# A change to a kernel

A Trainium2 kernel in Tile for eight cores. Each change is traced through the code before it is run; then its result is given, and at the end why.

## The inputs

From the reference program:

~~~python
D_MODEL = 1024
BATCH = 1
SEQ = 512
DEPTH = 2
GRID_W = 64
CTX_LEN = 256
HEAD_DIM = 64
GROUP_W = D_MODEL // 4
A_HEADS = GROUP_W // HEAD_DIM
A_KV = A_HEADS // 2
B_HEADS = GROUP_W // HEAD_DIM
B_KV = B_HEADS // 2
F_CH = 64
F_GROUPS = GROUP_W // F_CH
R_HEADS = GROUP_W // HEAD_DIM
MIX_W = 4 * GROUP_W
Q_BLOCK = 128
WINDOW = 128
RET_CHUNK = 128
ROPE_THETA = 10000.0
FF_DIM = -(-8 * D_MODEL // (3 * 256)) * 256
ALPHA = (2.0 * DEPTH) ** 0.25
BETA = (8.0 * DEPTH) ** -0.25
NORM_EPS = 1e-6
NEG_INF = -1e30
F32 = jnp.float32
SPLITS = (A_HEADS * HEAD_DIM, A_KV * HEAD_DIM, A_KV * HEAD_DIM,
          B_HEADS * HEAD_DIM, B_KV * HEAD_DIM, B_KV * HEAD_DIM,
          F_GROUPS * F_CH,
          GROUP_W, GROUP_W, GROUP_W, GROUP_W)
SPLIT_IDX = tuple(int(i) for i in np.cumsum(SPLITS)[:-1])
IN_W = sum(SPLITS)
kernel_name = 'hybrid_parallel_group_dit_block'
_drawn_inputs = setup_float32
def setup_float32(seed: int = 0) -> dict:
    key = jax.random.key(0)
    ks = jax.random.split(key, 20)
    D = D_MODEL
    def nrm(k, shape, s):
        return jax.random.normal(k, shape, F32) * s
    gamma0 = 1.0 - 2.0 ** (-5.0 - jnp.arange(R_HEADS, dtype=F32))
    decay_logit = jnp.log(gamma0 / (1.0 - gamma0))
    return {
        'x': nrm(ks[0], (BATCH, SEQ, D), 1.0),
        'c': nrm(ks[1], (BATCH, D), 1.0),
        'ctx': nrm(ks[2], (BATCH, CTX_LEN, D), 1.0),
        'c_ctx': nrm(ks[3], (D,), 1.0),
        'w_mod': nrm(ks[4], (DEPTH, D, 6 * D), 0.5 * D ** -0.5),
        'b_mod': nrm(ks[5], (DEPTH, 6 * D), 0.02),
        'w_in': nrm(ks[6], (DEPTH, D, IN_W), D ** -0.5),
        'a_q_norm': 1.0 + nrm(ks[7], (DEPTH, HEAD_DIM), 0.02),
        'a_k_norm': 1.0 + nrm(ks[8], (DEPTH, HEAD_DIM), 0.02),
        'b_sink': nrm(ks[9], (DEPTH, B_HEADS), 0.5),
        'f_mix': nrm(ks[10], (DEPTH, F_GROUPS, F_CH, F_CH), F_CH ** -0.5),
        'r_decay': decay_logit[None, None, :] + nrm(ks[11], (DEPTH, 2, R_HEADS), 0.05),
        'r_gn_w': 1.0 + nrm(ks[12], (DEPTH, GROUP_W), 0.02),
        'w_out': nrm(ks[13], (DEPTH, MIX_W, D), BETA * MIX_W ** -0.5),
        'ln1_w': 1.0 + nrm(ks[14], (DEPTH, D), 0.02),
        'ln1_b': nrm(ks[15], (DEPTH, D), 0.02),
        'w_gate_up': nrm(ks[16], (DEPTH, D, 2 * FF_DIM), D ** -0.5),
        'w_down': nrm(ks[17], (DEPTH, FF_DIM, D), BETA * FF_DIM ** -0.5),
        'ln2_w': 1.0 + nrm(ks[18], (DEPTH, D), 0.02),
        'ln2_b': nrm(ks[19], (DEPTH, D), 0.02),
    }
def setup_float32(seed=0):
    import zlib
    import numpy as np
    out = dict(_drawn_inputs(seed))
    spreads = {}
    factors = {'ctx': 3.921,
     'c_ctx': 2.954,
     'b_mod': 5.306,
     'a_q_norm': 33.922,
     'a_k_norm': 29.09,
     'b_sink': 25.64,
     'r_gn_w': 51.831}
    for name, (base, spread) in spreads.items():
        noise = np.random.default_rng([zlib.crc32(name.encode()), seed]).standard_normal(out[name].shape)
        drawn = base * np.exp(spread * noise) if base else spread * noise
        out[name] = __import__('jax').numpy.asarray(drawn.astype(out[name].dtype))
    for name, factor in factors.items():
        out[name] = (out[name] * factor).astype(out[name].dtype)
    return out
def setup_inputs():
    return {k: jnp.asarray(v).astype(jnp.bfloat16) for k, v in setup_float32(0).items()}
~~~

## The kernel

This version passes the check below. Parts that the changes do not touch are left out, as marked.

~~~python
import numpy as np
import ml_dtypes
import concourse.bass as bass
from concourse import mybir
BF = mybir.dt.bfloat16
F32 = mybir.dt.float32
F16 = mybir.dt.float16
AF = mybir.ActivationFunctionType
OP = mybir.AluOpType
AX = mybir.AxisListType
GROUPS = [list(range(8))]
D = 1024
# ... lines 13 to 15 left out
EPS = 1e-6
# ... lines 17 to 32 left out
def _tables():
# ... lines 34 to 37 left out
    rope = np.zeros((8, 128, 4, 96), np.float32)
    d = np.arange(128) % 64
    for c in range(8):
# ... lines 41 to 46 left out
        sg = np.where(d % 32 < 16, 1.0, -1.0)[:, None]
# ... lines 48 to 51 left out
        sg = np.where(d < 32, 1.0, -1.0)[:, None]
# ... lines 53 to 59 left out
    ps = np.zeros((128, 128))
# ... lines 61 to 65 left out
    cst = np.stack([eye, pg, ps], 1)
    cc = np.arange(64)
# ... lines 68 to 109 left out
    return dict(rope=rope, cst=cst.astype(bf), chan=chan.astype(bf),
                dist=dist.astype(np.float32), msk2=msk2, km=km.astype(bf), qm=qm.astype(bf), four=four.astype(bf), mask=mask.astype(bf))
def kernel(tc, ins, outs):
# ... lines 113 to 117 left out
    with contextlib.ExitStack() as st:
        cp = st.enter_context(tc.tile_pool(name="cp", bufs=1))
# ... lines 120 to 122 left out
        s1 = st.enter_context(tc.tile_pool(name="s1", bufs=1))
# ... lines 124 to 127 left out
        def b1(shape, dt=F32):
            return p1.tile(shape, dt, name="b1")
        def ot(shape):
            return po.tile(shape, F32, name="ot")
        def b2():
            return p2.tile([128, 2, 512], F32, name="b2")
        def exchange(dst, src, repeat=None, rearrange=None):
            with tc.collective(replica_groups=GROUPS, shared_outs=[dst], sems=1) as cc:
                (recv,) = cc.sems
                kw = {"repeat": repeat} if repeat else {"rearrange": rearrange}
                inc = cc.remote_dma_broadcast_einops(dst, src, remote_sem=recv, **kw)
# ... lines 139 to 152 left out
        cst = cp.tile([128, 3, 128], BF, name="cst")
        nc.sync.dma_start(out=cst[:, 0, :], in_=dt_["cst"][:, 0, :])
        ident = cst[:, 0, :]
        wm0 = wp.tile([128, 6144], BF, name="wmod")
        nc.sync.dma_start(out=wm0[:, 0:2048], in_=ins["w_mod"][0, :, 0:2048])
        xt = ap.tile([96, D], BF, name="sV")
# ... lines 159 to 161 left out
        def gate(dst, src, eng=nc.vector):
            eng.tensor_copy(dst, src)
        def warm(n, rhs):
            t = ot([128, 512])
            for _ in range(n):
                tc.keep_in_program_order(nc.tensor.matmul(t[:], onesD[:], rhs, start=True, stop=True))
# ... lines 168 to 172 left out
        def load_win(l):
            w = wp.tile([128, 8, 2304], BF, name="win")
            src = ins["w_in"][l].rearrange("(k p) n -> p k n", p=128)
            win[l] = w
            return [lambda k=k: nc.sync.dma_start(out=w[:, k, :], in_=src[:, k, :]) for k in range(8)], [w[0:1, k, 0:1] for k in range(8)]
        def load_wout(l):
            w = wp.tile([128, 4, 2, 1024], BF, name="wout")
            src = ins["w_out"][l]
            fs, gs = [], []
            for g, (lo, j) in enumerate(((0, 0), (64, 0), (0, 1), (64, 1))):
                fs.append(lambda g=g, lo=lo, j=j: nc.sync.dma_start(out=w[lo:lo + 64, :, j, :],
                          in_=src[256 * g:256 * g + 256, :].rearrange("(h d) n -> d h n", h=4)))
# ... lines 185 to 187 left out
        def load_wgu(l, src0=None):
            w = wp.tile([128, 8, 2, HC], BF, name="wgu")
            src = ins["w_gate_up"][l].rearrange("(k p) n -> p k n", p=128)
            for j in range(2):
                if src0 is not None:
                    gate(w[0:1, 0, j, 0:1], src0, nc.gpsimd)
                nc.sync.dma_start(out=w[:, :, j, :], in_=src[:, :, bass.ds(pid * HC + j * FF, HC)])
            wgu[l] = w
        def load_wdn(l):
            w = wp.tile([128, 8, 3, 1024], BF, name="wdn")
            src = ins["w_down"][l].rearrange("(r i) n -> i r n", r=8)
            wdn[l] = w
            fs, gs = [], []
            for j in range(3):
                m = min(128, HC - 128 * j)
                for q in range(4):
                    fs.append(lambda j=j, q=q, m=m: nc.sync.dma_start(out=w[0:m, 2 * q:2 * q + 2, j, :], in_=src[128 * j:128 * j + m, 2 * q:2 * q + 2, :]))
                    gs.append(w[0:1, 2 * q, j, 0:1])
            return fs, gs
        four = cp.tile([128, 8, 2, 384], BF, name="four")
        Pb = [cp.tile([128, 1024], BF, name="Pb%d" % i) for i in range(2)]
        PRb = [cp.tile([128, 384], BF, name="PRb%d" % i) for i in range(2)]
        msk2 = cp.tile([96, 2], F32, name="msk2")
        maskb = cp.tile([128, 2, 8 * 96], BF, name="maskb")
        chan = cp.tile([64, 2, 128], BF, name="chan")
        fmx = cp.tile([64, 2, 64], BF, name="fmx")
        prl = cp.tile([64, 128], BF, name="prl")
        rope = cp.tile([128, 4, 96], F32, name="rope")
        rdec = cp.tile([128, 4], BF, name="rdec")
        bsnk = cp.tile([128, 2], BF, name="bsnk")
        def load_rope():
            nc.sync.dma_start(out=rope[:], in_=dt_["rope"][bass.ds(pid, 1), :, :, :].rearrange("o p a t -> (o p) a t"))
            nc.scalar.dma_start(out=cst[:, 1:3, :], in_=dt_["cst"][:, 1:3, :])
        KK = cp.tile([128, 8, 528], BF, name="KK")
        QQ = cp.tile([128, 3, 384], BF, name="QQ")
        es = cp.tile([1, 384], BF, name="es")
        sel = cp.tile([1, 128], BF, name="sel")
        fch = cp.tile([128, 128], BF, name="fch")
# ... lines 226 to 230 left out
        def load_dist():
            nc.sync.dma_start(out=KK[64:66, :, 0:192], in_=dt_["km"][:, :, :])
            nc.sync.dma_start(out=QQ[65:66, 0:2, :], in_=dt_["qm"][:, :, :])
            for i, nm in enumerate(("ln1_w", "ln1_b", "ln2_w", "ln2_b")):
# ... lines 235 to 250 left out
        prb = cp.tile([96, 128], BF, name="prb")
# ... lines 252 to 257 left out
        onesD = cp.tile([128, 128], BF, name="onesD")
        nc.vector.memset(onesD[:], 1.0 / D)
        ones64 = cp.tile([128, 128], BF, name="ones64")
# ... lines 261 to 263 left out
        epst = cp.tile([128, 1], F32, name="epst")
        nc.vector.memset(epst[:], EPS)
        def cols(src, n, name, dt=F32):
            t = cp.tile([128, n], dt, name=name)
            ps = b1([128, n], BF)
            nc.tensor.transpose(ps[:], src, ident[0:n, 0:n])
            nc.vector.tensor_copy(t[:], ps[:])
            return t
        pcc = cols(prc[:], 2, "pcc")
        cv = cp.tile([128, 2], F32, name="cv")
        nc.scalar.activation(cv[:], pcc[:], AF.Exp, scale=-1.0)
        nc.vector.tensor_scalar(cv[:], cv[:], 1.0, None, OP.add)
        nc.vector.reciprocal(cv[:], cv[:])
        cs = cp.tile([128, 2], BF, name="cs")
        nc.vector.tensor_tensor(cs[:], cv[:], pcc[:], OP.mult)
        def mod_send(l, w, a0, a1, tag):
            n = (a1 - a0) * 2
            ps = b1([128, n])
            for a in range(a0, a1):
                nc.tensor.matmul(ps[:, 2 * (a - a0):2 * (a - a0) + 2], w[:, 128 * a:128 * a + 128], cs[:], start=True, stop=True)
            snd = cp.tile([128, n], F32, name="ms" + tag)
            nc.vector.tensor_copy(snd[:], ps[:])
            rcv = ap.tile([128, 8, n], F32, name="hT" if tag == "b" else "rV")
            exchange(rcv[:], snd[:], repeat="R p f -> S p R f")
            return rcv, snd
        mods = [cp.tile([128, 48, 2], F32, name="mod%d" % l) for l in range(2)]
        def mod_finish(l, rcv, a0, a1):
            m = mods[l]
            mf = m[:, a0:a1, :]
            nc.vector.tensor_reduce(mf.rearrange("p a v -> p (a v)"), rcv[:].rearrange("p r f -> p f r"), AX.X, OP.add)
            nc.vector.tensor_tensor(mf, mf, prbT[:, 48 * l + a0:48 * l + a1].unsqueeze(2).to_broadcast([128, a1 - a0, 2]), OP.add)
            for a in (8, 32):
                if a0 <= a < a1:
                    nc.vector.tensor_scalar(m[:, a:a + 8, :], m[:, a:a + 8, :], 1.0, None, OP.add)
# ... lines 298 to 301 left out
        xT = s1.tile([128, 8, 96], BF, name="xb")
        psx = b1([128, 8, 96], BF)
        for k in range(8):
            nc.tensor.transpose(psx[:, k, :], xt[:, 128 * k:128 * k + 128], ident[0:96, 0:96])
# ... lines 306 to 315 left out
        def dec_consts():
            rd = cp.tile([128, 4], F32, name="rd")
            rm = cp.tile([128, 4], F32, name="rm")
# ... lines 319 to 321 left out
            nc.scalar.activation(rd[:], rd[:], AF.Exp, scale=-1.0)
            nc.scalar.activation(rd[:], rd[:], AF.Ln, bias=1.0)
            lg = cp.tile([128, 4], F32, name="lg")
            nc.vector.tensor_tensor(lg[:], rm[:], rd[:], OP.subtract)
            nc.vector.tensor_scalar(lg[:], lg[:], -1e-20, None, OP.min)
            snk = cp.tile([128, 2], F32, name="snk")
            nc.vector.tensor_copy(snk[:], bsnk[:])
            snk8 = cp.tile([128, 2], F32, name="snk8")
            nc.vector.tensor_scalar(snk8[:], snk[:], 8.0, None, OP.mult)
            return lg, snk, snk8
        def make_dec(l, dist):
            dec = cp.tile([96, 8, 384], BF, name="dec")
            for lo, n in ((0, 704), (704, 240)):
                da = s1.tile([96, n], F32, name="z")
                db = ap.tile([96, n], F32, name="xn" if l == 0 else "rV")
                tc.keep_in_program_order(nc.scalar.activation(da[:], dist[:, 0, lo:lo + n], AF.Exp, scale=lg[0:96, 2 * l:2 * l + 1]))
                tc.keep_in_program_order(nc.scalar.activation(db[:], dist[:, 1, lo:lo + n], AF.Exp, scale=lg[0:96, 2 * l + 1:2 * l + 2]))
                if lo == 0:
                    nc.vector.tensor_tensor(da[:], da[:], db[:], OP.add)
                else:
                    tc.keep_in_program_order(nc.gpsimd.tensor_tensor(da[:], da[:], db[:], OP.add))
                a = da[:]
                win_ = lambda s0, n0, s1_, n1: bass.AP(a.tensor, a.offset, [list(a.ap[0]), [s0, n0], [s1_, n1]] if s1_ == 1 else [list(a.ap[0]), [s0, n0], [s1_, 8], [1, n1 // 8]])
                if lo == 0:
                    gm = [s1.tile([96, 704], BF, name=nm) for nm in ("zb", "sq")]
                    for i in range(2):
                        nc.vector.tensor_scalar(gm[i][:], da[:], msk2[:, i:i + 1], None, OP.mult)
                    w4 = [bass.AP(t[:].tensor, t[:].offset, [list(t[:].ap[0]), [32, 8], [sp_, 8], [1, 32]]) for t, sp_ in zip(gm, (32, 64))]
                    nc.vector.tensor_tensor(dec[:, :, 0:256].rearrange("p r (a t) -> p r a t", a=8), w4[0], w4[1], OP.add)
                else:
                    tc.keep_in_program_order(nc.gpsimd.tensor_copy(dec[:, :, 256:384], win_(16, 8, 1, 128)))
            return dec
# ... lines 354 to 359 stand in the diff
                zb = s1.tile([128, 8, T_], BF, name="zb")[:]
            lastb[0] = zb.rearrange("p k t -> p (k t)")[:, 0:512]
            sq = s1.tile([128, 8, T_], BF, name="sq")
            ps = b1([128, 2, T_])
            for hb in range(2):
                sl = slice(4 * hb, 4 * hb + 4)
                if srcb is None:
                    nc.gpsimd.tensor_copy(zb[:, sl], src[:, sl])
                nc.scalar.activation(sq[:, sl], src[:, sl], AF.Square)
            for k in range(8):
                nc.tensor.matmul(ps[:, 0, :], onesD[:], zb[:, k, :], start=(k == 0), stop=(k == 7))
            for k in range(8):
                nc.tensor.matmul(ps[:, 1, :], onesD[:], sq[:, k, :], start=(k == 0), stop=(k == 7))
            return ps
        def lnnorm(src, T_, ps, d=None):
            mu, rs = ps[:, 0, :], s1.tile([128, T_], F32, name="rs")
            ms = s1.tile([128, T_], F32, name="ms")
            if d is None:
                d = s1.tile([128, 8, T_], F32, name="z")
            bc = lambda t: t.unsqueeze(1).to_broadcast([128, 4, T_])
            nc.scalar.activation(ms[:], mu, AF.Square)
            nc.vector.tensor_tensor(rs[:], ps[:, 1, :], ms[:], OP.subtract)
            nc.vector.tensor_scalar(rs[:], rs[:], 0.0, None, OP.max)
            nc.scalar.activation(rs[:], rs[:], AF.Ln, bias=epst[:])
            nc.scalar.activation(rs[:], rs[:], AF.Exp, scale=-0.5)
            for hb in range(2):
                sl = slice(4 * hb, 4 * hb + 4)
                nc.vector.tensor_tensor(d[:, sl], src[:, sl], bc(mu), OP.subtract)
            for hb in range(2):
# ... lines 389 to 397 stand in the diff
                    o = out(k)[:, :, sl]
                    x_ = d[:, k, :].rearrange("p (h t) -> p h t", h=2)[:, :, sl]
                    sc, sh = m[:, 24 * which + 8 + k, v:v + 1], m[:, 24 * which + k, v:v + 1]
                    e = pat[i]
                    i += 1
                    if e == "a":
# ... lines 404 to 415 stand in the diff
                ks = slice(4 * hb, 4 * hb + 4)
# ... lines 417 to 423 stand in the diff
                    nc.vector.scalar_tensor_tensor(z[:, ks], ax[:, ks], ALPHA, z[:, ks], OP.mult, OP.add)
                else:
# ... lines 426 to 442 stand in the diff
            CT = l == 0
            TP = 96 if CT else 64
            parts = tparts(l)
            if l == 0:
                ps0 = lnstats(xT[:], 96, srcb=xT[:])
                warm(12, flat(xT))
                d0 = lnnorm(xT[:], 96, ps0)
# ... lines 450 to 462 stand in the diff
                    tc.keep_in_program_order(nc.vector.tensor_scalar(tab[:, i + s, :], rope[:, s, :], pc[:, c0 + l:c0 + l + 1], None, OP.mult))
            cosK, sinK, cosQ, sinQ = (tab[:, i, :] for i in range(4))
            w = win[l]
# ... lines 466 to 495 stand in the diff
            nc.tensor.matmul(pr[:], ones64[:], sqa[:], start=True, stop=True)
            rsA = s1.tile([128, 3, 96], F32, name="zb")
            rsAf = rsA[:].rearrange("p i t -> p (i t)")
            nc.scalar.activation(rsAf, pr[:], AF.Ln, bias=epst[:])
            nc.scalar.activation(rsAf, rsAf, AF.Exp, scale=-0.5)
            v3 = lambda t, b, a, n: t[:, b, 96 * a:96 * (a + n)].rearrange("p (i t) -> p i t", i=n)
            def rot(groups, perm):
                n = sum(g[0].shape[1] for g in groups)
                xc = sp.tile([128, 4, 96], BF, name="xc")
                xs = sp.tile([128, 4, 96], BF, name="xs")
                o = 0
                for src, ct, st_ in groups:
                    k_ = src.shape[1]
                    bc = lambda t: t.unsqueeze(1).to_broadcast([128, k_, 96])
                    nc.vector.tensor_tensor(xc[:, o:o + k_], src, bc(ct), OP.mult)
                    nc.vector.tensor_tensor(xs[:, o:o + k_], src, bc(st_), OP.mult)
                    o += k_
                pr = b1([128, n, 96])
                nc.tensor.matmul(pr[:], ident, xc[:, 0:n], start=True, stop=False)
# ... lines 515 to 546 stand in the diff
            for s in range(2):
                nc.tensor.matmul(psf[:, s, :], chan[:, s, 64:128], fmx[:, l, :], start=True, stop=True)
            nc.scalar.copy(fch[0:64, :], psf[:].rearrange("p s e -> p (s e)"))
            warm(12, flat(hT))
            if l == 0:
                dec = make_dec(0, dist)
# ... lines 553 to 558 left out
            NQ = 384 if CT else 256
# ... lines 560 to 563 left out
            sM = ap.tile([128, 8, 2, QW], BF, name="sV")
# ... lines 565 to 568 left out
            mxb = s1.tile([128, 6], BF, name="mxb")
            def maxes(gi):
                lo = 64 * gi
                for n in range(nq):
                    mx = sp.tile([128, 1], F32, name="mx")
                    S = b2()
                    q = QQ[:, gi, 128 * n:128 * n + 128]
                    if n < 2:
                        for b in range(2):
                            nc.tensor.matmul(S[:, b, 0:384].rearrange("p (r t) -> p r t", r=4), q, KK[:, 4 * b:4 * b + 4, 96 * gi:96 * gi + 96],
                                             start=True, stop=(gi == 0))
                            if gi == 1:
                                nc.tensor.matmul(S[:, b, 0:384], ident, maskb[:, n, 384 * b:384 * b + 384], start=False, stop=True)
                        nc.vector.tensor_reduce(mx[:], S[:, :, 0:384], AX.XY, OP.max)
                    else:
                        kk = KK[:, :, 96 * gi:96 * gi + 96].rearrange("p r (h t) -> p r h t", h=2)[:, :, :, 32:48]
                        nc.tensor.matmul(S[:, 0, 0:256].rearrange("p (r h t) -> p r h t", r=8, h=2), q, kk, start=True, stop=True)
                        nc.vector.tensor_reduce(mx[:], S[:, 0, 0:256], AX.X, OP.max)
                    mo = mxb[:, 3 * gi + n:3 * gi + n + 1]
                    if gi == 0:
                        nc.vector.tensor_scalar(mo, mx[:], -1.0, None, OP.mult)
                    else:
                        nc.vector.tensor_scalar(mo, mx[:], snk8[:, l:l + 1], -1.0, OP.max, OP.mult)
            def rows(gi):
                tpn = b1([1, 384], BF)
                for n in range(nq):
                    nc.tensor.transpose(tpn[0:1, 128 * n:128 * n + 128], mxb[:, 3 * gi + n:3 * gi + n + 1], ident)
                nc.scalar.copy(QQ[64:65, gi, 0:NQ], tpn[0:1, 0:NQ])
                if gi == 1:
                    nc.scalar.activation(es[0:1, 0:NQ], tpn[0:1, 0:NQ], AF.Exp, scale=0.125, bias=snk[0:1, l:l + 1])
            def scores(gi, g):
                lo = 64 * gi
                S = b2()
                per = RG // 2
                P = Pb[g % 2][:, 0:RG * NQ]
                for i in range(RG):
                    r = RG * g + i
                    reg = S[0:96, i // per, (i % per) * NQ:(i % per) * NQ + NQ]
                    nc.tensor.matmul(reg, KK[:, r, 96 * gi:96 * gi + 96], QQ[:, gi, 0:NQ], start=True, stop=(gi == 0), skip_group_check=True)
                    if gi == 1:
                        for n in range(2):
                            nc.tensor.matmul(reg[:, 128 * n:128 * n + 128], maskb[:, n, 96 * r:96 * r + 96], ident,
                                             start=False, stop=(n == 1), skip_group_check=True)
                nc.scalar.activation(P[0:96].rearrange("p (b t) -> p b t", b=2), S[0:96, :, 0:per * NQ], AF.Exp, scale=0.125)
                return P
            def values(gi, g, P, O):
                for i in range(RG):
                    r = RG * g + i
                    nc.tensor.matmul(O[:, 0:NQ], rV[:, r, 64 * gi:64 * gi + 128], P[:, NQ * i:NQ * i + NQ],
                                     start=(r == 0), stop=(gi == 0 and r == 7), skip_group_check=True)
                if gi == 1 and g == 8 // RG - 1:
                    nc.tensor.matmul(O[:, 0:NQ], sel[0:1, :], es[0:1, 0:NQ], start=False, stop=True, skip_group_check=True)
            def finish(gi, O):
# ... lines 622 to 629 stand in the diff
                nc.tensor.matmul(S[:, 0:NQ], KK[:, r, 192:288], QQ[:, 2, 0:NQ], start=True, stop=True)
                PR = PRb[r % 2]
                nc.vector.scalar_tensor_tensor(PR[0:96, 0:NQ], S[:, 0:NQ], 0.125, dec[:, 7 - r, 0:NQ], OP.mult, OP.mult)
                return PR
            def ret_values(r, PR, O):
                nc.tensor.matmul(O[0:64, 0:NQ], rV[:, r, 192:256], PR[:, 0:NQ], start=(r == 0), stop=(r == 7))
            maxes(0)
            if l == 0:
# ... lines 638 to 641 left out
                for f, g in zip(wout_, wout_g):
                    gate(g, KK[0:1, 7, 527:528], nc.gpsimd)
                    f()
                wm1 = wp.tile([128, 6144], BF, name="wmod")
                for q in range(2):
                    gate(wm1[0:1, 3072 * q:3072 * q + 1], KK[0:1, 7, 527:528], nc.gpsimd)
# ... lines 648 to 653 stand in the diff
                for i in range(8):
                    gate(wdg[i], KK[0:1, 7, 527:528], nc.gpsimd)
                    wdf[i]()
            uA = ap.tile([128, 8, 128], BF, name="sT")
            nc.vector.memset(uA[96:128], 0.0)
            for b in range(2):
                pu = b1([96, 4, 128])
                for r in range(4):
                    nc.tensor.matmul(pu[:, r, :], KK[:, 4 * b + r, 288:384], fch[:], start=True, stop=True)
                nc.scalar.copy(uA[0:96, 4 * b:4 * b + 4, :], pu[:])
            rows(0)
            maxes(1)
            OF = ot([64, 384])
            for r in range(8):
                for s in range(2):
                    nc.tensor.matmul(OF[:, 0:NQ], uA[:, r, 64 * s:64 * s + 64], four[:, r, s, 0:NQ],
                                     start=(r == 0 and s == 0), stop=(r == 7 and s == 1))
            put(0, 1, lambda o, f: nc.scalar.copy(o, f(OF[:])))
            rows(1)
            e1 = s1.tile([128, 4, 96], F32, name="zb")
            e1v = e1[64:128]
            tc.keep_in_program_order(nc.vector.tensor_scalar(e1v, sg[64:128], -80.0, None, OP.max))
            nc.scalar.activation(e1v, e1v, AF.Exp, scale=-1.0)
            nc.scalar.activation(e1v, e1v, AF.Ln, bias=1.0)
            nc.scalar.activation(e1v, e1v, AF.Exp, scale=-1.0)
            tc.keep_in_program_order(nc.vector.tensor_tensor(sg[64:128], sg[64:128], e1v, OP.mult))
            tc.keep_in_program_order(nc.vector.tensor_tensor(sg[64:128], sg[64:128], pc[64:128, 4 + 4 * l:8 + 4 * l].unsqueeze(2).to_broadcast([64, 4, 96]), OP.mult))
# ... lines 681 to 686 left out
            OA = ot([128, 384])
            OR = ot([64, 384])
            prev = None
            for g in range(NG):
# ... lines 691 to 695 left out
                if prev is not None:
                    values(0, g - 1, prev, OA)
                prev = P
            def ret_norm():
                sqr = s1.tile([64, 384], BF, name="sq")
                nc.scalar.activation(sqr[:, 0:NQ], OR[:, 0:NQ], AF.Square)
                vr = b1([64, 384])
                nc.tensor.matmul(vr[:, 0:NQ], ones64[0:64, 0:64], sqr[:, 0:NQ], start=True, stop=True)
                rl = s1.tile([64, 384], F32, name="z")
                nc.scalar.activation(rl[:, 0:NQ], vr[:, 0:NQ], AF.Ln, bias=epst[0:64])
                nc.scalar.activation(rl[:, 0:NQ], rl[:, 0:NQ], AF.Exp, scale=-0.5)
                put(64, 1, lambda o, f: nc.vector.tensor_tensor(o, f(OR[:]), f(rl[:]), OP.mult))
# ... lines 708 to 710 left out
            OB = b1([128, 384])
# ... lines 712 to 720 left out
            warm(16, Pb[0][:, 0:512])
            finish(1, OB)
            rM = ap.tile([128, 8, 2, QW], BF, name="rM")
            exchange(rM[:], sM[:], rearrange="R p S j f -> S p R j f")
            for i in range(6 if l == 0 else 8, 12):
                gate(wdg[i], rM[0:1, 7, 0, 0:1], nc.gpsimd)
# ... lines 727 to 735 stand in the diff
                        nc.tensor.matmul(o.rearrange("p (r t) -> p r t", r=2), wout[l][:, h, j, 128 * m:128 * m + 128],
                                         rM[:, 2 * h:2 * h + 2, j, :], start=(i == 0), stop=(i == 7))
# ... lines 738 to 747 stand in the diff
            act_set(SILU)
# ... lines 749 to 755 stand in the diff
            for j in range(3):
                mm = min(128, HC - 128 * j)
                hd = hdt[:, j]
                for b in range(2):
                    g = b1([128, 8, HT])
                    u = ot([128, 8, HT])
# ... lines 762 to 767 left out
                    nc.vector.tensor_tensor(hd[0:mm, :, HT * b:HT * b + HT], sgu[0:mm], u[0:mm], OP.mult)
# ... lines 769 to 771 left out
                if l == 0:
                    for k in range(3 * j, min(8, 3 * j + 3)):
                        gate(wg[k], hd[0:1, 4, TP - 1:TP])
# ... lines 775 to 777 left out
                for f in load_wout(1)[0]:
                    f()
                dist = load_dtab()
                dec = make_dec(1, dist)
                load_wgu(1)
# ... lines 783 to 793 stand in the diff
        fs = ap.tile([64, 1024], BF, name="sT")
        nc.vector.tensor_copy(fs[:], fo[:])
        fr = wp.tile([64, 8, 1024], BF, name="wout")
        exchange(fr[:], fs[:], repeat="R p f -> S p R f")
        nc.sync.dma_start(out=outs[0][0].rearrange("(r p) f -> p r f", r=8), in_=fr[:])
~~~

## The check

Each version is built for the chip and then run in the instruction-level simulator with its race detector on. The run must end, and the outputs must be finite and agree with the reference within bounds. A version can fail by a data race, a semaphore race, a deadlock, NaN or inf, wrong values, a read of memory that it has not written, or a refusal by the build. The simulator fills memory that was never written with NaN and refuses most reads of bytes that still belong to an earlier tile. Tile gives a tile its slot at its first write; tiles of one tag take their slots in the order in which the code first writes them, while other ready work may be reordered; a deadlock over slots is found when the kernel is built.

## Change 1, to the kernel above

~~~diff
--- before.py
+++ after.py
@@ -354,6 +354,74 @@
         def tparts(l):
             return [(slice(0, 32), 0), (slice(32, 48), 1)] if l == 0 else [(slice(0, 32), 0)]
         lastb = [None]
+        identF = cp.tile([96, 96], F32, name="identF")
+        nc.vector.tensor_copy(identF[:], ident[0:96, 0:96])
+        def ln_consts(lnT):
+            cz = cp.tile([128, 2, 16, 4], BF, name="cz")
+            cf = cp.tile([128, 2, 16, 5], F32, name="cf")
+            cm = cp.tile([96, 4, 5], F32, name="cm")
+            onesF = s1.tile([128, 96], F32, name="ms")
+            nc.vector.memset(onesF[:], 1.0)
+            v = lnT[:].rearrange("p (h s a) -> p h s a", h=2, s=2)
+            w_, b_ = v[:, :, 0], v[:, :, 1]
+            nc.vector.memset(cz[:, :, :, 0], 1.0 / D)
+            nc.vector.tensor_scalar(cz[:, :, :, 1], w_, 1.0 / D, None, OP.mult)
+            nc.vector.scalar_tensor_tensor(cz[:, :, :, 2], w_, 1.0 / D, w_, OP.mult, OP.mult)
+            nc.vector.scalar_tensor_tensor(cz[:, :, :, 3], w_, 2.0 / D, b_, OP.mult, OP.mult)
+            nc.vector.tensor_copy(cf[:, :, :, 0:3], cz[:, :, :, 1:4])
+            nc.vector.tensor_scalar(cf[:, :, :, 3], b_, 1.0 / D, None, OP.mult)
+            nc.vector.scalar_tensor_tensor(cf[:, :, :, 4], b_, 1.0 / D, b_, OP.mult, OP.mult)
+            ps = b1([96, 4, 5])
+            for h in range(2):
+                for l_ in range(2):
+                    for k in range(8):
+                        nc.tensor.matmul(ps[:, 2 * h + l_, :], onesF[:], cf[:, h, 8 * l_ + k, :], start=(k == 0), stop=(k == 7))
+            nc.vector.tensor_copy(cm[:], ps[:])
+            return cz, cm
+        def norm_pair(z, l, which, T_, second):
+            zb = s1.tile([128, 8, T_], BF, name="zb")
+            sq = s1.tile([128, 8, T_], BF, name="sq")
+            lastb[0] = zb[:].rearrange("p k t -> p (k t)")[:, 0:512]
+            ps = b1([T_, 6])
+            for hb in range(2):
+                sl = slice(4 * hb, 4 * hb + 4)
+                nc.gpsimd.tensor_copy(zb[:, sl], z[:, sl])
+                nc.scalar.activation(sq[:, sl], z[:, sl], AF.Square)
+            for hb in range(2):
+                for k in range(4 * hb, 4 * hb + 4):
+                    nc.tensor.matmul(ps[:, 0:4], zb[:, k, :], cz[:, which, 8 * l + k, :], start=(k == 0), stop=(k == 7), skip_group_check=True)
+                for k in range(4 * hb, 4 * hb + 4):
+                    nc.tensor.matmul(ps[:, 4:6], sq[:, k, :], cz[:, which, 8 * l + k, 0:3:2], start=False, stop=(k == 7), skip_group_check=True)
+            V = nc.vector
+            c = s1.tile([96, 6], F32, name="stc")[0:T_]
+            t = s1.tile([96, 8], F32, name="stt")[0:T_]
+            a = s1.tile([96, 2], F32, name="sta")[0:T_]
+            b = s1.tile([96, 2], F32, name="stb")[0:T_]
+            m_ = cm[0:T_, 2 * which + l]
+            mu, rs = a[:, 0:1], a[:, 1:2]
+            V.tensor_copy(c, ps[:])
+            V.tensor_copy(mu, c[:, 0:1])
+            V.scalar_tensor_tensor(rs, mu, mu, c[:, 4:5], OP.mult, OP.subtract)
+            V.tensor_scalar(rs, rs, -1.0, 0.0, OP.mult, OP.max)
+            nc.gpsimd.tensor_scalar(rs, rs, EPS, -0.5, OP.add, OP.pow)
+            def spread(v):
+                o = b1([128, 2, T_])
+                for i in range(2):
+                    nc.tensor.matmul(o[:, i, :], v[:, i:i + 1].to_broadcast([T_, 128]), identF[0:T_, 0:T_], start=True, stop=True)
+                return o
+            A = spread(a)
+            if not second:
+                return A, None
+            V.scalar_tensor_tensor(t[:, 0:3], m_[:, 0:3], mu, c[:, 1:4], OP.mult, OP.subtract)
+            V.tensor_tensor(t[:, 3:4], t[:, 1:2], c[:, 2:3], OP.subtract)
+            V.scalar_tensor_tensor(t[:, 3:4], t[:, 3:4], mu, c[:, 5:6], OP.mult, OP.add)
+            V.scalar_tensor_tensor(t[:, 3:4], t[:, 3:4], rs, t[:, 2:3], OP.mult, OP.subtract)
+            V.scalar_tensor_tensor(t[:, 3:4], t[:, 3:4], rs, m_[:, 4:5], OP.mult, OP.add)
+            V.scalar_tensor_tensor(b[:, 0:1], t[:, 0:1], rs, m_[:, 3:4], OP.mult, OP.subtract)
+            V.scalar_tensor_tensor(b[:, 1:2], b[:, 0:1], b[:, 0:1], t[:, 3:4], OP.mult, OP.subtract)
+            V.tensor_scalar(b[:, 1:2], b[:, 1:2], -1.0, 0.0, OP.mult, OP.max)
+            nc.gpsimd.tensor_scalar(b[:, 1:2], b[:, 1:2], EPS, -0.5, OP.add, OP.pow)
+            return A, spread(b)
         def lnstats(src, T_, srcb=None):
             zb = srcb
             if zb is None:
@@ -389,9 +457,8 @@
                 sl = slice(4 * hb, 4 * hb + 4)
                 nc.vector.tensor_tensor(d[:, sl], d[:, sl], bc(rs[:]), OP.mult)
             return d
-        def mod_apply(d, l, which, parts, out):
+        def mod_apply(d, l, which, parts, out, pat="vagvavgvavagvavg"):
             m = mods[l]
-            pat = "vagvavgvavagvavg" if len(parts) == 2 else "vavgvavv"
             i = 0
             for k in range(8):
                 for sl, v in parts:
@@ -404,12 +471,7 @@
                         nc.scalar.activation(o, x_, AF.Identity, scale=sc, bias=sh)
                     else:
                         (nc.vector if e == "v" else nc.gpsimd).tensor_scalar(o, x_, sc, sh, OP.mult, OP.add)
-        def modulate(src, l, which, T_, parts, out, srcb=None):
-            ps = lnstats(src, T_, srcb)
-            warm(8, lastb[0])
-            d = lnnorm(src, T_, ps)
-            mod_apply(d, l, which, parts, out)
-        def post_norm(y, ax, l, which, T_, parts, final=False):
+        def post_norm(ys, ax, l, which, T_, parts, nxt=None):
             m = mods[l]
             z = s1.tile([128, 8, T_], F32, name="z")
             for hb in range(2):
@@ -417,7 +479,7 @@
                 for sl, v in parts:
                     n = sl.stop - sl.start
                     f = lambda t: t.rearrange("p k (h t) -> p k h t", h=2)[:, :, :, sl]
-                    yv = y[:, hb, 0:4 * T_].rearrange("p (k t) -> p k t", k=4)
+                    yv = ys[hb][:, 0, 0:4 * T_].rearrange("p (k t) -> p k t", k=4)
                     gv = m[:, 24 * which + 16 + 4 * hb:24 * which + 20 + 4 * hb, v].unsqueeze(2).unsqueeze(3).to_broadcast([128, 4, 2, n])
                     nc.vector.tensor_tensor(f(z[:, ks]), f(yv), gv, OP.mult)
                 if ax.shape[2] == T_:
@@ -426,17 +488,28 @@
                     f = lambda t: t.rearrange("p k (h t) -> p (k h) t", h=2)[:, :, 0:32]
                     nc.vector.scalar_tensor_tensor(f(z[:, ks]), f(ax[:, ks]), ALPHA, f(z[:, ks]), OP.mult, OP.add)
             warm(5, Pb[0][:, 0:512])
-            ps = lnstats(z[:], T_)
-            warm(9, lastb[0])
-            d = lnnorm(z[:], T_, ps, z)
-            xn = ap.tile([128, 8, T_], BF if final else F32, name="xn")
+            A, B = norm_pair(z, l, which, T_, nxt is not None)
+            warm(8, lastb[0])
+            xn = ap.tile([128, 8, T_], F32 if nxt else BF, name="xn")
+            hs = [slice(0, 4), slice(4, 8)]
+            bc = lambda p_, i: p_[:, i, :].unsqueeze(1).to_broadcast([128, 4, T_])
+            for sl in hs:
+                nc.vector.tensor_tensor(z[:, sl], z[:, sl], bc(A, 0), OP.subtract)
+                nc.vector.tensor_tensor(z[:, sl], z[:, sl], bc(A, 1), OP.mult)
             for k in range(8):
                 wc = lnT[:, 32 * which + 8 * l + k:32 * which + 8 * l + k + 1]
-                bc = lnT[:, 32 * which + 16 + 8 * l + k:32 * which + 16 + 8 * l + k + 1]
-                if k % 2:
-                    nc.scalar.activation(xn[:, k, :], d[:, k, :], AF.Identity, scale=wc, bias=bc)
+                b_ = lnT[:, 32 * which + 16 + 8 * l + k:32 * which + 16 + 8 * l + k + 1]
+                e = ("aaaagvva" if nxt else "aaavvvav")[k]
+                if e == "a":
+                    nc.scalar.activation(xn[:, k, :], z[:, k, :], AF.Identity, scale=wc, bias=b_)
                 else:
-                    nc.vector.tensor_scalar(xn[:, k, :], d[:, k, :], wc, bc, OP.mult, OP.add)
+                    (nc.vector if e == "v" else nc.gpsimd).tensor_scalar(xn[:, k, :], z[:, k, :], wc, b_, OP.mult, OP.add)
+            if nxt:
+                e = z
+                for sl in hs:
+                    nc.vector.tensor_tensor(e[:, sl], xn[:, sl], bc(B, 0), OP.add)
+                    nc.vector.tensor_tensor(e[:, sl], e[:, sl], bc(B, 1), OP.mult)
+                mod_apply(e, *nxt, "agagaagavvavvavv" if len(nxt[2]) == 2 else "agaavavv")
             return xn
         xcur = xT
         for l in range(2):
@@ -450,13 +523,10 @@
                 mod_finish(0, m0r, 0, 16)
             if l == 0:
                 lg, snk, snk8 = dec_consts()
-            hT = ap.tile([128, 8, 96], BF, name="hT")
-            hTk = lambda k: hT[:, k, :].rearrange("p (h t) -> p h t", h=2)
-            p96 = [(slice(0, 32), 0), (slice(32, 48), 1)]
-            if l == 0:
-                mod_apply(d0, 0, 0, p96, hTk)
-            else:
-                modulate(xcur[:], l, 0, 96, p96, hTk)
+            if l == 0:
+                hT = ap.tile([128, 8, 96], BF, name="hT")
+                p96 = [(slice(0, 32), 0), (slice(32, 48), 1)]
+                mod_apply(d0, 0, 0, p96, lambda k: hT[:, k, :].rearrange("p (h t) -> p h t", h=2))
             tab = cp.tile([128, 4, 96], F32, name="tab")
             for i, c0 in ((0, 2), (2, 0)):
                 for s in range(2):
@@ -466,30 +536,34 @@
             X = b2()
             Y = b2()
             V = ot([96, 512])
-            xt_ = [(0, 0, 256), (0, 1, 0), (0, 2, 128), (1, 0, 768), (1, 1, 512), (1, 2, 640)]
-            yt_ = [(0, 0, 1536), (0, 1, 1664), (0, 2, 1280), (0, 3, 1408), (1, 0, 1024), (1, 1, 1152), (1, 2, 2048), (1, 3, 2176)]
-            for k in range(8):
-                fl = lambda first: dict(start=(k == 0 and first), stop=(k == 7), skip_group_check=True)
-                for P_, lst in ((X, xt_), (Y, yt_)):
-                    for bk, i, c0 in lst:
-                        nc.tensor.matmul(P_[:, bk, 96 * i:96 * i + 96], w[:, k, c0:c0 + 128], hT[:, k, :], **fl(i == 0))
-                nc.tensor.matmul(V[:, 0:256].rearrange("p (a b) -> p a b", a=2), hT[:, k, :],
-                                 w[:, k, 0:1024].rearrange("p (a b) -> p a b", a=2)[:, :, 384:512], **fl(True))
-                nc.tensor.matmul(V[:, 256:512], hT[:, k, :], w[:, k, 1792:2048], **fl(False))
+            U = ot([128, 512])
+            pm = lambda t, b, i: t[:, b, 96 * i:96 * i + 96]
+            gx = [(pm(X, 0, 0), 256, 1), (pm(X, 0, 1), 0, 0), (pm(X, 0, 2), 128, 0),
+                  (pm(X, 1, 0), 768, 1), (pm(X, 1, 1), 512, 0), (pm(X, 1, 2), 640, 0)]
+            gr = [(pm(Y, 0, 0), 1536, 1), (pm(Y, 0, 1), 1664, 0), (pm(Y, 0, 2), 1280, 0), (pm(Y, 0, 3), 1408, 0)]
+            gu_ = [(U[:, 96 * i:96 * i + 96], c0, i == 0) for i, c0 in enumerate((1024, 1152, 2048, 2176))]
+            def inproj(lst, ks):
+                if lst is None:
+                    for k in ks:
+                        nc.tensor.matmul(V[:, 0:256].rearrange("p (a b) -> p a b", a=2), hT[:, k, :],
+                                         w[:, k, 0:1024].rearrange("p (a b) -> p a b", a=2)[:, :, 384:512], start=(k == 0), stop=(k == 7), skip_group_check=True)
+                        nc.tensor.matmul(V[:, 256:512], hT[:, k, :], w[:, k, 1792:2048], start=False, stop=(k == 7), skip_group_check=True)
+                    return
+                for k in ks:
+                    for o, c0, first in lst:
+                        nc.tensor.matmul(o, w[:, k, c0:c0 + 128], hT[:, k, :], start=(k == 0 and bool(first)), stop=(k == 7), skip_group_check=True)
+            groups = (gx, gr, None, gu_)
+            K0 = 6 if l == 0 else 0
+            for k in range(K0):
+                for g_ in groups:
+                    inproj(g_, [k])
+            for g_ in groups:
+                inproj(g_, range(K0, 8))
             sT = ap.tile([64, 8, 528], BF, name="sT")
             sV = ap.tile([96, 8, 256], BF, name="sV")
             if l == 1:
                 tc.keep_in_program_order(nc.gpsimd.memset(QQ[64:65, 0:2, :], 0.0))
             tc.keep_in_program_order(nc.gpsimd.memset(sV[:, :, 64:128], 1.0))
-            for i, o in ((0, 0), (1, 128)):
-                nc.scalar.copy(sV[:, :, o:o + 64].rearrange("p (v r) e -> p v r e", v=2),
-                               V[:, 128 * i:128 * i + 128].rearrange("p (v e) -> p v e", v=2).unsqueeze(2).to_broadcast([96, 2, 4, 64]))
-            VR = V[:, 256:512].rearrange("p (h e) -> p h e", h=4)
-            vm = s1.tile([96, 4], F32, name="vm")
-            nc.vector.tensor_reduce(vm[:], VR, AX.X, OP.add)
-            nc.vector.tensor_scalar(vm[:], vm[:], 1.0 / 64, None, OP.mult)
-            for r in range(2):
-                nc.vector.tensor_tensor(sV[:, r::2, 192:256], VR, vm[:].unsqueeze(2).to_broadcast([96, 4, 64]), OP.subtract)
             sqa = s1.tile([128, 288], BF, name="sq")
             nc.scalar.activation(sqa[:], X[:, 0, 0:288], AF.Square)
             pr = b1([128, 288])
@@ -515,32 +589,44 @@
                 nc.tensor.matmul(pr[:], perm, xs[:, 0:n], start=False, stop=True)
                 return pr
             gc, gs = rope[:, 0, :], rope[:, 1, :]
-            rr_ = rot([(v3(Y, 0, 0, 4), rope[:, 2, :], rope[:, 3, :])], cst[:, 2, :])
+            bc2 = lambda t: t.unsqueeze(2).to_broadcast([64, 2, 2, 96])
+            bc4 = lambda t: t.unsqueeze(1).to_broadcast([64, 4, 96])
+            hv = lambda t: t.rearrange("p i (r t) -> p i r t", r=2)
+            okr = sT[:, :, 192:288].rearrange("p (i a r) t -> p a i r t", i=2, a=2)
+            oqr = sT[:, :, 480:528].rearrange("p (i a r) t -> p a i r t", i=2, a=2)
+            oqa = sT[:, :, 384:432].rearrange("p (i a r) t -> p a i r t", i=2, a=2)
+            oqb = sT[:, :, 432:480].rearrange("p (i a r) t -> p a i r t", i=2, a=2)
+            ou = sT[:, :, 288:384].rearrange("p (i a r) t -> p a i r t", i=2, a=2)
+            ra = rot([(v3(X, 0, 0, 1), cosK, sinK), (v3(X, 0, 1, 2), cosQ, sinQ)], cst[:, 1, :])
             rb = rot([(v3(X, 1, 0, 3), gc, gs)], cst[:, 1, :])
-            ra = rot([(v3(X, 0, 0, 1), cosK, sinK), (v3(X, 0, 1, 2), cosQ, sinQ)], cst[:, 1, :])
-            H2 = lambda t, o: t[o:o + 64]
             for par in range(2):
                 o = 64 * par
-                okr = sT[:, :, 192:288].rearrange("p (i a r) t -> p a i r t", i=2, a=2)
-                oqr = sT[:, :, 480:528].rearrange("p (i a r) t -> p a i r t", i=2, a=2)
-                oqa = sT[:, :, 384:432].rearrange("p (i a r) t -> p a i r t", i=2, a=2)
-                oqb = sT[:, :, 432:480].rearrange("p (i a r) t -> p a i r t", i=2, a=2)
-                ou = sT[:, :, 288:384].rearrange("p (i a r) t -> p a i r t", i=2, a=2)
-                bc2 = lambda t: t.unsqueeze(2).to_broadcast([64, 2, 2, 96])
-                hv = lambda t: t.rearrange("p i (r t) -> p i r t", r=2)
+                nc.vector.tensor_tensor(sT[:, 4 * par:4 * par + 4, 0:96], bc4(ra[o:o + 64, 0]), bc4(rsA[o:o + 64, 0]), OP.mult)
+                nc.vector.tensor_tensor(oqa[:, par], hv(ra[o:o + 64, 1:3]), hv(rsA[o:o + 64, 1:3]), OP.mult)
+                nc.scalar.copy(sT[:, 4 * par:4 * par + 4, 96:192], bc4(rb[o:o + 64, 0]))
+                nc.scalar.copy(oqb[:, par], hv(rb[o:o + 64, 1:3]))
+            rr_ = rot([(v3(Y, 0, 0, 4), rope[:, 2, :], rope[:, 3, :])], cst[:, 2, :])
+            for par in range(2):
+                o = 64 * par
                 nc.scalar.copy(okr[:, par], bc2(rr_[o:o + 64, 0:2]))
                 nc.scalar.copy(oqr[:, par], hv(rr_[o:o + 64, 2:4]))
-                nc.scalar.copy(ou[:, par], bc2(v3(Y, 1, 0, 2)[o:o + 64]))
-                bc4 = lambda t: t.unsqueeze(1).to_broadcast([64, 4, 96])
-                nc.scalar.copy(sT[:, 4 * par:4 * par + 4, 96:192], bc4(rb[o:o + 64, 0]))
-                nc.scalar.copy(oqb[:, par], hv(rb[o:o + 64, 1:3]))
-                nc.vector.tensor_tensor(sT[:, 4 * par:4 * par + 4, 0:96], bc4(ra[o:o + 64, 0]), bc4(rsA[o:o + 64, 0]), OP.mult)
-                nc.vector.tensor_tensor(oqa[:, par], hv(ra[o:o + 64, 1:3]), hv(rsA[o:o + 64, 1:3]), OP.mult)
+            for i, o in ((0, 0), (1, 128)):
+                nc.scalar.copy(sV[:, :, o:o + 64].rearrange("p (v r) e -> p v r e", v=2),
+                               V[:, 128 * i:128 * i + 128].rearrange("p (v e) -> p v e", v=2).unsqueeze(2).to_broadcast([96, 2, 4, 64]))
+            VR = V[:, 256:512].rearrange("p (h e) -> p h e", h=4)
+            vm = s1.tile([96, 4], F32, name="vm")
+            nc.vector.tensor_reduce(vm[:], VR, AX.X, OP.add)
+            nc.vector.tensor_scalar(vm[:], vm[:], 1.0 / 64, None, OP.mult)
+            for r in range(2):
+                nc.vector.tensor_tensor(sV[:, r::2, 192:256], VR, vm[:].unsqueeze(2).to_broadcast([96, 4, 64]), OP.subtract)
+            u3 = U[:, 0:192].rearrange("p (i t) -> p i t", i=2)
+            nc.scalar.copy(ou[:, 0], bc2(u3[0:64]))
+            nc.vector.tensor_copy(ou[:, 1], bc2(u3[64:128]))
             rV = ap.tile([128, 8, 256], BF, name="rV")
             tc.keep_in_program_order(nc.gpsimd.memset(rV[96:128], 0.0))
             sg = ap.tile([128, 4, 96], F32, name="sg")
             for par in range(2):
-                nc.scalar.copy(sg[64:128].rearrange("p (i a) t -> p a i t", a=2)[:, par], v3(Y, 1, 2, 2)[64 * par:64 * par + 64])
+                nc.scalar.copy(sg[64:128].rearrange("p (i a) t -> p a i t", a=2)[:, par], U[64 * par:64 * par + 64, 192:384].rearrange("p (i t) -> p i t", i=2))
             a2a = dict(rearrange="R p S f -> S p R f")
             exchange2([(KK[0:64], sT[:], a2a), (rV[0:96], sV[:], a2a)])
             psf = b1([64, 2, 64])
@@ -622,8 +708,7 @@
                 lp, vp = (64, 0) if gi == 0 else (0, 64)
                 li = s1.tile([128, NQ], F32, name="zb")
                 lv = li[vp:vp + 64]
-                nc.scalar.activation(lv, O[lp:lp + 64, 0:NQ], AF.Ln)
-                nc.scalar.activation(lv, lv, AF.Exp, scale=-1.0)
+                nc.vector.reciprocal(lv, O[lp:lp + 64, 0:NQ])
                 put(vp, 0, lambda o, f: nc.vector.tensor_tensor(o, f(O[vp:vp + 64]), f(lv), OP.mult))
             def ret_scores(r):
                 S = b1([96, 384])
@@ -648,6 +733,7 @@
                     nc.sync.dma_start(out=wm1[:, 3072 * q:3072 * q + 3072], in_=ins["w_mod"][1, :, 3072 * q:3072 * q + 3072])
                 load_wgu(0, KK[0:1, 7, 527:528])
                 lnT = cols(prl[:], 64, "lnT")
+                cz, cm = ln_consts(lnT)
                 mod_finish(0, m0r, 16, 48)
             else:
                 wdf, wdg = load_wdn(l)
@@ -727,9 +813,9 @@
                 wdf[i]()
             sgv = sg[64:128].rearrange("p h (r t) -> p (h r) t", r=2)[:, :, 0:QW]
             nc.vector.tensor_tensor(rM[64:128, :, 1, :], rM[64:128, :, 1, :], sgv, OP.mult)
-            y = b2()
+            y = [b2(), b2()]
             for m in range(8):
-                o = y[:, m // 4, (m % 4) * TP:(m % 4) * TP + TP]
+                o = y[m // 4][:, 0, (m % 4) * TP:(m % 4) * TP + TP]
                 i = 0
                 for j in range(2):
                     for h in range(4):
@@ -738,10 +824,9 @@
                         i += 1
             if l == 0:
                 m1r, m1s = mod_send(1, wm1, 0, 48, "c")
-            xn = post_norm(y, xcur, l, 0, TP, parts)
             HT = TP // 2
             sH = ap.tile([128, 2, 8, HT], BF, name="hT")
-            modulate(xn[:], l, 1, TP, parts, lambda k: sH[:, :, k, :])
+            xn = post_norm(y, xcur, l, 0, TP, parts, (l, 1, parts, lambda k: sH[:, :, k, :]))
             rH = wp.tile([128, 2, 8, 8, HT], BF, name="wmod")
             exchange2([(rH[:, h], sH[:, h], dict(repeat="R p k t -> S p R k t")) for h in range(2)])
             warm(10, sH[:].rearrange("p h k t -> p (h k t)")[:, 0:512])
@@ -749,7 +834,7 @@
             if l == 0:
                 mod_finish(1, m1r, 0, 48)
                 wf, wg = load_win(1)
-            yd = b2()
+            yd = [b2(), b2()]
             rhs_ = []
             hrt = ap.tile([128, 2, 3, 8, TP], BF, name="sT")
             hdt, rht = hrt[:, 0], hrt[:, 1]
@@ -783,11 +868,15 @@
             for j in range(3):
                 rh, mm = rhs_[j]
                 for m in range(8):
-                    o = yd[:, m // 4, (m % 4) * TP:(m % 4) * TP + TP]
+                    o = yd[m // 4][:, 0, (m % 4) * TP:(m % 4) * TP + TP]
                     for r in range(8):
                         nc.tensor.matmul(o, wdn[l][0:mm, r, j, 128 * m:128 * m + 128], rh[0:mm, r, :],
                                          start=(j == 0 and r == 0 and m % 4 == 0), stop=(j == 2 and r == 7), skip_group_check=True)
-            xcur = post_norm(yd, xn, l, 1, TP, parts, final=(l == 1))
+            nxt = None
+            if l == 0:
+                hT = ap.tile([128, 8, 96], BF, name="hT")
+                nxt = (1, 0, p96, lambda k, hT=hT: hT[:, k, :].rearrange("p (h t) -> p h t", h=2))
+            xcur = post_norm(yd, xn, l, 1, TP, parts, nxt)
         fo = b1([64, 1024], BF)
         for k in range(8):
             nc.tensor.transpose(fo[:, 128 * k:128 * k + 128], xcur[:, k, :], ident)
~~~

### Trace

1. Diff, hunk by hunk.
 - identF: cp, 96x96 fp32. `ln_consts` adds cz, cf, cm (cp), onesF (s1 tag "ms") and one b1 bank.
 - `norm_pair` adds zb, sq, stc, stt, sta, stb (s1), one b1 for sums, and one or two b1 for `spread`.
 - `mod_apply` takes `pat`; `modulate` goes. `post_norm` takes two y tiles and `nxt`, and writes hT or sH itself.
 - hT is allocated for layer 0 only at the loop head; layer 1's is made at layer 0's end.
 - In-projection: U (ot) replaces bank 1 of Y; groups are reordered. The sV and sT copies move.
 - `finish`: one DVE reciprocal replaces Ln and Exp.
 - y and yd become pairs of b2 tiles, with bank 0 of each used.

2. Names. Who fills cz and cm before `norm_pair` reads them? `cz, cm = ln_consts(lnT)` runs in layer 0 right after `lnT = cols(prl[:], 64, "lnT")`, before the first `post_norm`; the closure sees kernel-level names. `p96` is bound in layer 0's branch and used at layer 0's end. hT of layer 1 is bound there too, before layer 1's `inproj` reads it. The lambda fixes it with `hT=hT`.

3. ln_consts indices. lnT has 64 columns as (h s a), 2x2x16; column 32*which+16*s+8*l+k matches the reads in `post_norm`. cz columns: 1/D, w/D, w²/D, 2wb/D. cf: w/D, w²/D, 2wb/D, b/D, b²/D. All of cf (0:3, 3, 4) is written before the matmul. Eight accumulating matmuls per group run to completion before the next group's `start`; the Trainium skill's PSUM page says a start clears bits, not data, so finished groups keep their values. onesF is 128x96, cf slice 128x5, output 96x5, both fp32. cm[2*h+l_] agrees with `cm[0:T_, 2 * which + l]`.

4. Sums bank. First trip: k=0 writes ps[:,0:4] with start, clearing the bank on the quadrants written (T_=96: three, T_=64: two). Then `ps[:, 4:6]` with start=False finds clear bits and overwrites; k=1 to 3 add. At hb=1, k=4..7 have start False for both, and the last stops. Could an sq matmul, whose ScalarE input may be ready before the gpsimd zb copy, go ahead of the start? Both instructions write one bank of one tile on TensorE, and same-bank TensorE pairs get queue order; matmuls complete in program order. Were they swapped, column 4 would add onto stale bits. The kept queue order closes it, though it rests on the scheduler.

5. Algebra. c = (mean z, mean wz, mean w²z, mean 2wbz, mean z², mean w²z²); the step slice `0:3:2` picks 1/D and w²/D, so columns 4 and 5 agree. rs: mu·mu−c4 is −var; times −1, max 0, plus EPS, to −0.5. For the second norm: t0 = m0·mu−c1, b0 = t0·rs−m3 = −mean(xn). t1−c2 = m1·mu−2c2, times mu plus c5 gives the weighted square sum S. t2 = m2·mu−c3 is minus the cross term, so S·rs−t2, times rs, plus m4 is mean(xn²). b1 = b0²−that = −var. The base of each power is at least EPS, so no NaN. `e = xn + B0` then times B1 is the second normalization. Rounding w² to bf16 is averaged over 1024 channels, and cm uses the same rounded columns.

6. Legality. The GPSIMD ops read a, b, z, lnT, mods and write SBUF only; PSUM A and B are read by VectorE, one PSUM input per instruction, the others starting at partition 0. `spread` multiplies a stationary fp32 [T_,128] broadcast by identF[0:T_,0:T_], giving value t in column t on all 128 partitions. The power operation on GPSIMD and a zero-step stationary operand are not ruled out by the printed lines; the Trainium skill does not say more. They remain small unknowns.

7. PSUM slots. Does y = [b2(), b2()] overfill? The old code wrote X and Y interleaved, k by k, so the pool holds at least two; y's two, then yd's two after y's readers, fit. U and V are two live ot tiles; OA and OR were both live in the old code, so two exist. The next `warm` takes an ot only after the copies from V or those from U. b1: ps dies at `V.tensor_copy(c, ps[:])`; A takes another slot and B may take ps's. B's inputs come from c and cm, not from readers of A, so two slots suffice. ra, rb, rr_: ra and rb are read before rr_ is made in program order, easier than before.

8. In-projection, layer 0: k=0..5 across all groups, then k=6,7 per group; layer 1: all eight per group. At k=0, banks X0, X1, Y0, U and V each see start on their first entry only, and later entries find clear bits. At k=7 stop. U columns: 1024 and 1152 in 0:192, 2048 and 2176 in 192:384, the old Y bank 1 order. `ou[:, 0]` takes partitions 0–63 and `ou[:, 1]` 64–127, as the par loop did. sT columns 0:528 are all still written: seven slices, both halves. sV 0:64, 64:128 (memset), 128:192, 192:256 are complete.

9. hT lifetime. Does layer 1's hT write collide with sH under tag "hT"? First-write order is hT0, the `rcv` of `mod_send` with tag "b", sH0, hT1, sH1. sH0's readers (exchange and `warm(10`) precede the FFN whose result yd feeds z, so the slot can be freed with no cycle. xn: the second one is written after `scalar_tensor_tensor` has read the first into z. z serves as e in place, with its xn readers ahead of it; make_dec(1) takes tag z after sH has been formed.

10. Pattern lengths: "agagaagavvavvavv" is 16 for 8x2 parts, "agaavavv" is 8, both xn patterns 8. mods[1] is complete: `mod_finish(1, m1r, 0, 48)` runs before layer 0's second `post_norm`. Final call: nxt None returns (A, None), B is never used, and xn is BF for the transposes.

11. finish: denominators sit at O[lp:lp+64], positive sums; reciprocal reads PSUM and writes SBUF partitions vp, then the product reads O[vp] and lv at the same partitions. The Exp/Ln pair had no other reader.

12. y matmul: per m, region (m%4)*TP, four 96-wide regions, 384 columns, within a bank; yd starts at m%4==0, j==0, r==0 in each tile, so each bank gets one clear before its other regions. Space added is about 1.5 KB per partition; the total cannot be formed.

13. Weighing: no certain fault emerged. The riskiest new access is the start=False write to `ps[:, 4:6]`, closed by the preceding start on `ps[:, 0:4]` with queue order in that bank. Residual doubt lies with the GPSIMD power operation and space. The forecast is that the version passes.

Verdict before the run: it passes the check (chance of passing: 77 in 100).

### Result

The version was refused by the build.

~~~text
AssertionError: tensor_scalar on nc.gpsimd: op0=add and op1=pow must each be one of bypass, add, subtract, mult, max, min, is_equal, is_gt, is_ge, is_le, is_lt, the Pool engine's TENSOR_SCALAR op set (neuron-cc: NCC_IXCG966 "Instruction engine check failed (Pool)"; a bit-vector op pair is a Vector-engine-only form there, NCC_IBIR766). not_equal and the bit-vector ops run on nc.vector.tensor_scalar; divide, pow, mod and abs_max on neither engine's tensor_scalar
~~~

## Trying a fix

The build refuses a `tensor_scalar` on `nc.gpsimd` with op0=add and op1=pow: pow is outside the Pool set it lists, and the message adds that neither engine's `tensor_scalar` runs pow. `norm_pair` brings it in twice, as `nc.gpsimd.tensor_scalar(rs, rs, EPS, -0.5, OP.add, OP.pow)` and the same form on `b[:, 1:2]`; the first is reached already in layer 0. Steps 6 and 13 left this operation open. Moving it to `nc.vector` would be refused too. A repair has to supply (var + EPS) to the power -0.5 from supported operations. `lnnorm` shows one: a ScalarE Ln with bias `epst`, then an Exp with scale -0.5. The statistics, `spread` and the fused second norm can stay, so both lines are replaced in place.

~~~diff
--- before.py
+++ after.py
@@ -404,5 +404,6 @@
             V.scalar_tensor_tensor(rs, mu, mu, c[:, 4:5], OP.mult, OP.subtract)
             V.tensor_scalar(rs, rs, -1.0, 0.0, OP.mult, OP.max)
-            nc.gpsimd.tensor_scalar(rs, rs, EPS, -0.5, OP.add, OP.pow)
+            nc.scalar.activation(rs, rs, AF.Ln, bias=epst[0:T_])
+            nc.scalar.activation(rs, rs, AF.Exp, scale=-0.5)
             def spread(v):
                 o = b1([128, 2, T_])
@@ -421,5 +422,6 @@
             V.scalar_tensor_tensor(b[:, 1:2], b[:, 0:1], b[:, 0:1], t[:, 3:4], OP.mult, OP.subtract)
             V.tensor_scalar(b[:, 1:2], b[:, 1:2], -1.0, 0.0, OP.mult, OP.max)
-            nc.gpsimd.tensor_scalar(b[:, 1:2], b[:, 1:2], EPS, -0.5, OP.add, OP.pow)
+            nc.scalar.activation(b[:, 1:2], b[:, 1:2], AF.Ln, bias=epst[0:T_])
+            nc.scalar.activation(b[:, 1:2], b[:, 1:2], AF.Exp, scale=-0.5)
             return A, spread(b)
         def lnstats(src, T_, srcb=None):
~~~

No pow remains. Each variance is clamped at 0 and gains EPS as the Ln bias, so the logarithm is finite, and `epst[0:T_]` covers the same partitions as the operand. No tile or bank is added, and Ln and Exp already stood at these points in the old norms. What the refusal may have hidden is the zero-step fp32 stationary operand in `spread`, the SBUF total or a slot order; those keep the chance well below certainty. Chance of passing: 76 in 100.

The patched version passed the check.

The patched version passed the check; it was not run on a chip. The patch cures the fault for the check: both pow lines are gone, and the same value is formed by supported operations. The fused second norm stays. Given up is only the placing of these two steps on GpSimd; they now stand on ScalarE. No printed line holds another pow. No run tested either hunk alone.

## Why change 1 failed

The rule comes from the build's message: both operations of a `tensor_scalar` on the Pool engine must be in its short set, and the power operation is in neither that set nor VectorE's `tensor_scalar`. Operand memory, shapes, slots and values play no part. Before the change, `lnnorm` formed the inverse square root with `AF.Ln` and `AF.Exp` on ScalarE, so no printed line needed a power.

On a chip. The build refuses this version, so no program exists and nothing reaches a chip.

The trace in hindsight. Step 6 went wrong. It checked that the GPSIMD operands lie in SBUF, then wrote that the power operation was "not ruled out by the printed lines" and left it among "small unknowns". The memory was checked; the ALU operation was not. Step 5 had even computed with that power as though it were available.

Printed evidence gave a warning: in the printed lines no other instruction uses `OP.pow`, and `lnnorm`, with the same inverse square root to form, uses `AF.Ln` and `AF.Exp`. GPSIMD `tensor_scalar` elsewhere takes `OP.mult, OP.add`. That did not prove a refusal, but it made the new operation the riskiest part of the change. Step 13 instead gave that place to the start=False write in `ps[:, 4:6]`, and named the power operation only as a residual doubt.

The other doubt in step 6, the zero-step stationary operand in `spread`, stands unchanged in the patched version, so the check accepts it. Step 4's start=False write is there too.

To carry over. When a change moves arithmetic to `nc.gpsimd.tensor_scalar`, check each of op0 and op1 against the Pool engine's set, not only the operands' memory; pow is in neither engine's `tensor_scalar`. An op that the passing kernel's printed lines never use needs that check before anything else.
